# A change to a kernel

A Trainium2 kernel in Tile for eight cores. Each change is traced through the code before it is run; then its result is given, and at the end why.

## The inputs

From the reference program:

~~~python
D_MODEL = 1024
BATCH = 1
SEQ = 4096
DEPTH = 1
MIX_WIDTH = D_MODEL
A_WIDTH = MIX_WIDTH // 2
A_HEADS = 4
A_HEAD_DIM = A_WIDTH // A_HEADS
CHUNK = 128
CONV_K = 5
B_WIDTH = MIX_WIDTH - A_WIDTH
B_HEAD_DIM = 64
B_Q_HEADS = B_WIDTH // B_HEAD_DIM
B_KV_HEADS = 2
Q_PER_KV = B_Q_HEADS // B_KV_HEADS
WINDOW = 128
BLOCK = 128
N_BUCKETS = 32
MAX_DISTANCE = 128
EPS = 1e-6
NEG_INF = -1e30
IN_COLS = (2 * A_WIDTH + A_WIDTH + A_WIDTH + A_WIDTH + 4 * A_HEADS
           + B_WIDTH + 2 * B_KV_HEADS * B_HEAD_DIM + B_WIDTH)
kernel_name = 'hybrid_mlstm_swa_parallel_heads'
_drawn_inputs = setup_float32
def setup_float32(seed: int = 0) -> dict:
    key = jax.random.key(0)
    ks = jax.random.split(key, 12)
    f32 = jnp.float32
    x = jax.random.normal(ks[0], (BATCH, SEQ, D_MODEL), f32)
    norm_w = 1.0 + 0.02 * jax.random.normal(ks[1], (DEPTH, D_MODEL), f32)
    w_in = jax.random.normal(ks[2], (DEPTH, D_MODEL, IN_COLS), f32) * (D_MODEL ** -0.5)
    conv_w = jax.random.normal(ks[3], (DEPTH, CONV_K, 2 * A_WIDTH), f32) * (CONV_K ** -0.5)
    conv_b = 0.02 * jax.random.normal(ks[4], (DEPTH, 2 * A_WIDTH), f32)
    ig_b = 0.1 * jax.random.normal(ks[5], (DEPTH, 2 * A_HEADS), f32)
    fg_b = (jnp.tile(jnp.linspace(3.0, 6.0, A_HEADS, dtype=f32), 2)[None, :]
            + 0.1 * jax.random.normal(ks[6], (DEPTH, 2 * A_HEADS), f32))
    gate_b = jnp.concatenate([ig_b, fg_b], axis=-1)
    mhn_w = 1.0 + 0.02 * jax.random.normal(ks[7], (DEPTH, A_WIDTH), f32)
    sink = 0.5 * jax.random.normal(ks[8], (DEPTH, B_Q_HEADS), f32)
    rel_bias = 0.5 * jax.random.normal(ks[9], (N_BUCKETS, B_Q_HEADS), f32)
    w_out = jax.random.normal(ks[10], (DEPTH, MIX_WIDTH, D_MODEL), f32) * (MIX_WIDTH ** -0.5)
    final_norm_w = 1.0 + 0.02 * jax.random.normal(ks[11], (D_MODEL,), f32)
    return {'x': x, 'norm_w': norm_w, 'w_in': w_in, 'conv_w': conv_w, 'conv_b': conv_b,
            'gate_b': gate_b, 'mhn_w': mhn_w, 'sink': sink, 'rel_bias': rel_bias,
            'w_out': w_out, 'final_norm_w': final_norm_w}
def setup_float32(seed=0):
    import zlib
    import numpy as np
    out = dict(_drawn_inputs(seed))
    spreads = {}
    factors = {'norm_w': 3.337,
     'conv_b': 46.183,
     'mhn_w': 23.536,
     'sink': 64.0,
     'rel_bias': 3.081,
     'final_norm_w': 8.004}
    for name, (base, spread) in spreads.items():
        noise = np.random.default_rng([zlib.crc32(name.encode()), seed]).standard_normal(out[name].shape)
        drawn = base * np.exp(spread * noise) if base else spread * noise
        out[name] = jnp.asarray(drawn.astype(out[name].dtype))
    for name, factor in factors.items():
        out[name] = (out[name] * factor).astype(out[name].dtype)
    return out
def setup_inputs():
    return {k: jnp.asarray(v).astype(jnp.bfloat16) for k, v in setup_float32(0).items()}
~~~

## The kernel

This version passes the check below.

~~~python
import math
import ml_dtypes
import numpy as np
import concourse.bass as bass
import concourse.tile as tile
from concourse import mybir
from concourse.kernels.custom_comms.mesh import (
    tile_mesh_allgather_device,
    tile_mesh_alltoall_device,
)
F32 = mybir.dt.float32
BF = mybir.dt.bfloat16
AF = mybir.ActivationFunctionType
ALU = mybir.AluOpType
AX = mybir.AxisListType
GROUPS = [list(range(8))]
NEG = -1e30
EPS = 1e-6
LN2 = math.log(2.0)
LN_SCALE = -0.5 * math.log(128.0)
DBG = None
def input_shard_spec():
    return {}
def _bucket(rel):
    n = abs(rel)
    ret = 16 if rel > 0 else 0
    if n < 8:
        return ret + n
    starts = [8, 12, 16, 23, 32, 46, 64, 91]
    return ret + 7 + sum(1 for s in starts if n >= s)
def _consts():
    bf = np.zeros((128, 128 + 512 + 512 + 512 + 128), np.float32)
    bf[0, 1664:1792] = 1.0
    bf[64, 1664:1792] = 1.0
    bf[:, 0:128] = np.eye(128)
    s = np.arange(128)[:, None]
    t = np.arange(128)[None, :]
    bf[:, 128:640] = np.tile(np.where(s <= t, 0.0, NEG), (1, 4))
    bf[:, 640:1152] = np.tile(np.where(s >= t, 0.0, NEG), (1, 4))
    for d in range(512):
        rel = d - 255
        if d < 511 and abs(rel) <= 128:
            bf[_bucket(rel), 1152 + d] = 1.0
        else:
            bf[32, 1152 + d] = NEG
    f = np.zeros((128, 160), np.float32)
    f[:, 0:128] = np.eye(128)
    for p in range(128):
        half, q, r = p // 64, (p % 64) // 32, p % 32
        if r < 12:
            rep, h = r // 4, r % 4
            f[p, 128 + q * 4 + h] = 1.0
            if half == 0 and rep == 0:
                f[p, 136 + q * 4 + h] = 1.0
            f[p, 144] = -1.0 if rep >= 1 else 0.0
            f[p, 145] = -1.0 if rep >= 2 else 0.0
            f[p, 146 + (half * 8 + q * 4 + h) % 14] = 0.0
    g = np.zeros((128, 16), np.float32)
    for p in range(128):
        half, q, r = p // 64, (p % 64) // 32, p % 32
        if r < 12:
            g[p, half * 8 + q * 4 + r % 4] = 1.0
    f = np.concatenate([f[:, :146], g], axis=1)
    core = np.zeros((8, 128, 16), np.float32)
    for c in range(8):
        core[c, :, 0] = 1.0 if c > 0 else 0.0
        core[c, :, 1] = 1.0 if c < 7 else 0.0
        core[c, :, 2] = 0.0 if c > 0 else NEG
        core[c, :, 3] = 0.0 if c < 7 else NEG
        core[c, 0:32, 4 + c] = 1.0
        core[c, 32:64, 4 + 7 - c] = 1.0
        core[c, (c // 4) * 32 + c % 4, 12] = 1.0
        core[c, :, 13] = 1.0 if c < 4 else 0.0
        core[c, :, 14] = 0.0 if c < 4 else 1.0
    return bf.astype(ml_dtypes.bfloat16), f, core
def kernel(tc, ins, outs):
    nc = tc.nc
    cbf_np, cf_np, core_np = _consts()
    cbf_d = nc.inline_tensor(cbf_np, name="cbf")
    cf_d = nc.inline_tensor(cf_np, name="cf")
    core_d = nc.inline_tensor(core_np, name="corec")
    x = ins["x"][0]
    w_in = ins["w_in"][0]
    w_out = ins["w_out"][0]
    out = outs[0][0]
    import contextlib
    ET = mybir.EngineType
    es = contextlib.ExitStack()
    with es:
        cp = es.enter_context(tc.tile_pool(name="const", bufs=1, side="left"))
        pp = es.enter_context(tc.psum_pool(name="ps", bufs=1))
        dp = es.enter_context(tc.tile_pool(name="dr", bufs=1, space=bass.MemoryType.DRAM))
        e2s = contextlib.ExitStack()
        e2 = e2s.enter_context(tc.tile_pool(name="e2", bufs=1, side="left"))
        early = contextlib.ExitStack()
        ep = early.enter_context(tc.tile_pool(name="early", bufs=1, side="right"))
        es.enter_context(tc.manual_schedule(engines={ET.PE, ET.Activation, ET.DVE, ET.Pool}))
        NB = {"M": 4, "A": 2, "T": 1, "V": 1}
        def bank(shape, dt=F32, tag="M"):
            return pp.tile(shape, dt, tag=tag, name="bank" + tag, bufs=NB[tag])
        def dbg(name, ap):
            if DBG is None:
                return
            d = nc.dram_tensor(name, list(ap.shape), ap.dtype)
            nc.sync.dma_start(out=d[...], in_=ap)
            DBG[name] = 1
        clock = [0.0]
        def mm(out, lhsT, rhs, **kw):
            n = 1
            for d in rhs.shape[1:]:
                n *= d
            clock[0] += max(n, 56) / 1950.0
            return nc.tensor.matmul(out, lhsT, rhs, **kw)
        def tr(out, in_, idn):
            clock[0] += 0.066
            return nc.tensor.transpose(out, in_, idn)
        act = nc.scalar.activation
        vec = nc.vector
        flags = set()
        def need(flag):
            while flag not in flags:
                yield None
        def until(t):
            while clock[0] < t:
                yield None
        def run(streams, optional=()):
            st = [[0.0, n, g, r, True] for n, (g, r) in enumerate(streams)]
            st += [[0.0, 99 + n, g, r, False] for n, (g, r) in enumerate(optional)]
            now = 0.0
            while any(e[4] for e in st):
                progressed = False
                for e in sorted(st, key=lambda e: (e[0], e[1])):
                    try:
                        c = next(e[2])
                    except StopIteration:
                        st.remove(e)
                        progressed = True
                        break
                    if c is not None:
                        now = max(now, e[0])
                        e[0] += c / e[3]
                        progressed = True
                        break
                    e[0] = max(e[0], now + 1e-6)
                if not progressed:
                    clock[0] += 0.5
        pid = nc.sync.partition_id()
        xs = cp.tile([128, 6, 1024], BF, name="xs")
        for i in range(4):
            nc.sync.dma_start(out=xs[:, 1 + i, :], in_=x[bass.ds(pid * 512 + i * 128, 128), :])
        cbf = cp.tile([128, 1792], BF, name="cbf_s")
        cf = cp.tile([128, 162], F32, name="cf_s")
        pc = cp.tile([128, 16], F32, name="pc_s")
        prow = ep.tile([128, 128], BF, name="prow")
        nc.vector.memset(prow[:], 0.0)
        gb = cp.tile([128, 16], BF, name="gb")
        sinkb = cp.tile([128, 8], BF, name="sinkb")
        rb = cp.tile([64, 8], BF, name="rb")
        vec.memset(rb[:], 0.0)
        vec.memset(rb[32:33, :], 1.0)
        mhnb = cp.tile([128, 512], BF, name="mhnb")
        fnwb = cp.tile([128, 1024], BF, name="fnwb")
        nc.scalar.dma_start(out=cbf[:, 0:128], in_=cbf_d[:, 0:128])
        warm = cp.tile([128, 1], F32, name="warm")
        vec.memset(warm[:], 1.0)
        act(out=warm[:], in_=warm[:], func=AF.Exp)
        nc.gpsimd.dma_start(out=prow[0:40, :], in_=ins["conv_w"][0].rearrange("j (c p) -> (j c) p", p=128))
        nc.gpsimd.dma_start(out=prow[40:48, :], in_=ins["conv_b"][0].rearrange("(c p) -> c p", p=128))
        nc.gpsimd.dma_start(out=prow[48:56, :], in_=ins["norm_w"][0].rearrange("(c p) -> c p", p=128))
        nc.gpsimd.dma_start(out=rb[0:32, :], in_=ins["rel_bias"][:, :])
        def wload(c0, name="w", pool=e2, n=512, bufs=4):
            t = pool.tile([128, 8, n], BF, name=name, bufs=bufs)
            nc.sync.dma_start(out=t[:], in_=w_in[:, c0:c0 + n].rearrange("(k p) c -> p k c", p=128))
            return t
        wv = wload(1024)
        nc.sync.dma_start(out=cbf[:, 1152:1792], in_=cbf_d[:, 1152:1792])
        nc.sync.dma_start(out=cf[:], in_=cf_d[:, :])
        nc.sync.dma_start(out=pc[:], in_=core_d[bass.ds(pid, 1), :, :].rearrange("a p k -> (a p) k"))
        wg = wload(2560, "wg", ep, 16, 1)
        nc.sync.dma_start(out=xs[:, 0, :], in_=x[bass.ds((pid * 512 + 3968) % 4096, 128), :])
        nc.sync.dma_start(out=xs[:, 5, :], in_=x[bass.ds((pid * 512 + 512) % 4096, 128), :])
        nc.sync.dma_start(out=gb[:], in_=ins["gate_b"][0:1, :].to_broadcast([128, 16]))
        nc.sync.dma_start(out=sinkb[:], in_=ins["sink"][0:1, :].to_broadcast([128, 8]))
        wkvb = wload(3088, "wkvb", e2, 256, 1)
        wqb = wload(2576)
        ident = cbf[:, 0:128]
        identf = cf[:, 0:128]
        lnsc = cp.tile([128, 3], F32, name="lnsc")
        vec.memset(lnsc[:, 0:1], LN_SCALE - LN2)
        vec.memset(lnsc[:, 1:2], LN_SCALE - 2 * LN2)
        vec.memset(lnsc[:, 2:3], -LN2)
        onesf = cp.tile([64, 128], F32, name="onesf")
        vec.memset(onesf[:], 1.0)
        mhalf = cp.tile([128, 4], F32, name="mhalf")
        vec.memset(mhalf[:], -0.5)
        WG = ep.tile([128, 8, 128], BF, name="WG")
        vec.memset(WG[:], 0.0)
        LT = cp.tile([128, 512], BF, name="LT")
        vec.memset(LT[64:128, :], 1.0)
        LTc = cp.tile([128, 4, 128], BF, name="LTc")
        vec.memset(LTc[64:128, :, :], 1.0)
        RB = cp.tile([128, 512], BF, name="RB")
        vec.memset(RB[0:64, :], 1.0)
        vaug = cp.tile([128, 4, 4, 130], BF, name="vaug")
        vec.memset(vaug[:, :, :, 128:130], 1.0)
        z1 = ep.tile([64, 2], F32, name="z1")
        vec.memset(z1[:, 0:1], 0.0)
        vec.memset(z1[:, 1:2], 1.0)
        mo = cp.tile([64, 9], F32, name="mo")
        vec.memset(mo[:], 0.0)
        pprow = bank([128, 64], BF)
        tr(pprow[:], prow[0:64, :], cbf[0:64, 0:64])
        pcol = cp.tile([128, 64], F32, name="pcol")
        vec.tensor_copy(pcol[:], pprow[:])
        def rsqrt(dst, src, scale, eps):
            nc.gpsimd.tensor_scalar(out=dst, in0=src, scalar1=scale, scalar2=eps, op0=ALU.mult, op1=ALU.add)
            nc.gpsimd.tensor_tensor(out=dst, in0=dst, in1=mhalf[:, 0:dst.shape[1]], op=ALU.pow)
        ss = cp.tile([128, 6], F32, name="ss")
        rs = cp.tile([128, 6], F32, name="rs")
        hT = e2.tile([128, 8, 768], BF, name="hT")
        HM = 128
        hns = {}
        def norm_a(i):
            hn = ep.tile([128, 1024], BF, name="hn", bufs=4)
            hns[i] = hn
            act(out=hn[:], in_=xs[:, i, :], func=AF.Square, accum_out=ss[:, i:i + 1])
            rsqrt(rs[:, i:i + 1], ss[:, i:i + 1], 1.0 / 1024, EPS)
            if i == 0:
                vec.tensor_tensor(out=rs[:, 0:1], in0=rs[:, 0:1], in1=pc[:, 0:1], op=ALU.mult)
            if i == 5:
                vec.tensor_tensor(out=rs[:, 5:6], in0=rs[:, 5:6], in1=pc[:, 1:2], op=ALU.mult)
            vec.tensor_scalar(out=hn[:], in0=xs[:, i, :], scalar1=rs[:, i:i + 1], scalar2=None, op0=ALU.mult)
        def norm_b(i):
            pt = bank([128, 8, 128], BF, "A")
            for k in range(8):
                tr(pt[:, k, :], hns[i][:, k * 128:(k + 1) * 128], ident)
            vec.tensor_tensor(
                out=hT[:, :, i * 128:(i + 1) * 128], in0=pt[:],
                in1=pcol[:, 48:56].unsqueeze(2).to_broadcast([128, 8, 128]), op=ALU.mult)
        def vproj(c):
            pv = bank([128, 512])
            for k in range(8):
                mm(pv[:], hT[:, k, HM + c * 128:HM + (c + 1) * 128], wv[:, k, :], start=(k == 0), stop=(k == 7))
            act(out=vaug[:, c, :, 0:128], in_=pv[:].rearrange("p (h d) -> p h d", h=4), func=AF.Copy)
        diag = ep.tile([128, 40, 128], BF, name="diag")
        def diags(a, b):
            for i in range(a, b):
                ii = (i % 5) * 8 + (4, 5, 6, 7, 0, 1, 2, 3)[i // 5]
                nc.gpsimd.tensor_scalar(out=diag[:, ii, :], in0=ident, scalar1=pcol[:, ii:ii + 1], scalar2=0.0, op0=ALU.mult, op1=ALU.add)
        norm_a(1)
        norm_a(2)
        norm_b(1)
        norm_a(3)
        norm_b(2)
        norm_a(4)
        norm_b(3)
        diags(0, 20)
        vproj(0)
        prb = bank([8, 512])
        mm(prb[:], rb[:, 0:8], cbf[0:64, 1152:1664], start=True, stop=True)
        rbt = ep.tile([8, 512], BF, name="rbt")
        vec.tensor_copy(rbt[:], prb[:])
        tscr = dp.tile([8, 128, 512], BF, name="tscr")
        nc.sync.dma_start(out=tscr[:, :, :], in_=rbt[:].unsqueeze(1).to_broadcast([8, 128, 512]))
        wk = wload(512)
        Bm = cp.tile([128, 8, 384], BF, name="Bm")
        ta = tscr[:, :, :]
        nc.sync.dma_start(out=Bm[:], in_=bass.AP(ta.tensor, ta.offset + 127, [[511, 128], [65536, 8], [1, 384]]))
        wq = wload(0)
        nc.sync.dma_start(out=cbf[:, 128:1152], in_=cbf_d[:, 128:1152])
        nc.sync.dma_start(out=mhnb[:], in_=ins["mhn_w"][0:1, :].to_broadcast([128, 512]))
        nc.sync.dma_start(out=fnwb[:], in_=ins["final_norm_w"][:].unsqueeze(0).to_broadcast([128, 1024]))
        for half in range(2):
            for q in range(2):
                p0 = half * 64 + q * 32
                g0 = half * 8 + q * 4
                for r in range(3):
                    vec.tensor_copy(WG[:, :, p0 + r * 4:p0 + r * 4 + 4], wg[:, :, g0:g0 + 4])
        norm_b(4)
        norm_a(0)
        norm_a(5)
        diags(20, 40)
        gsel = cp.tile([128, 16], F32, name="gsel")
        vec.tensor_tensor(out=gsel[:], in0=gb[:], in1=cf[:, 146:162], op=ALU.mult)
        gbias = cp.tile([128, 1], F32, name="gbias")
        vec.tensor_reduce(out=gbias[:], in_=gsel[:], axis=AX.X, op=ALU.add)
        pg = bank([128, 512])
        for k in range(8):
            mm(pg[:], WG[:, k, :], hT[:, k, HM:HM + 512], start=(k == 0), stop=(k == 7))
        def rev(ap):
            return ap[:, ::-1]
        fv = ep.tile([128, 512], F32, name="fv")
        af = ep.tile([128, 512], F32, name="af")
        li = ep.tile([64, 512], F32, name="li")
        lf = ep.tile([64, 512], F32, name="lf")
        Fc = ep.tile([64, 512], F32, name="Fc")
        av = ep.tile([64, 512], F32, name="av")
        cm = ep.tile([64, 512], F32, name="cm")
        ab = cp.tile([64, 2], F32, name="ab")
        abg = cp.tile([64, 8, 2], F32, name="abg")
        def split3(outs_, v, n, tmp):
            t0 = ep.tile([64, n], BF, name="sp0" + tmp)
            e1 = ep.tile([64, n], F32, name="sp1" + tmp)
            t1 = ep.tile([64, n], BF, name="sp2" + tmp)
            c = n / 512.0
            vec.tensor_copy(t0[:], v)
            yield c
            vec.scalar_tensor_tensor(out=e1[:], in0=t0[:], scalar=cf[0:64, 144:145], in1=v, op0=ALU.mult, op1=ALU.add)
            yield c
            vec.tensor_copy(t1[:], e1[:])
            yield c
            for dst, a, b in outs_:
                vec.scalar_tensor_tensor(out=dst, in0=t1[a:b, :], scalar=cf[a:b, 145:146], in1=e1[a:b, :], op0=ALU.mult, op1=ALU.add)
                yield c
        vproj(1)
        act(out=fv[64:128, :], in_=pg[64:128, :], func=AF.Identity, bias=gbias[64:128, :])
        act(out=li[0:32, :], in_=pg[0:32, :], func=AF.Identity, bias=gbias[0:32, :])
        act(out=rev(li[32:64, :]), in_=pg[32:64, :], func=AF.Identity, bias=gbias[32:64, :])
        act(out=af[64:128, :], in_=fv[64:128, :], func=AF.Abs)
        act(out=af[64:128, :], in_=af[64:128, :], func=AF.Exp, scale=-1.0)
        act(out=af[64:128, :], in_=af[64:128, :], func=AF.Ln, bias=1.0)
        norm_b(0)
        norm_b(5)
        vproj(2)
        vproj(3)
        Mx = cp.tile([64, 513], F32, name="Mx")
        Mv = Mx[:, 1:513]
        Mc = Mx[:, 0:512:128]
        Me = Mx[:, 128:513:128]
        ddb = cp.tile([128, 8], F32, name="ddb")
        dlb = cp.tile([128, 8, 8], F32, name="dlb")
        Wt = cp.tile([128, 4, 2, 4], F32, name="Wt")
        FL = cp.tile([128, 4, 2, 4], F32, name="FL")
        def gate_chain():
            vec.scalar_tensor_tensor(out=lf[0:32, :], in0=fv[64:96, :], scalar=0.0, in1=af[64:96, :], op0=ALU.min, op1=ALU.subtract)
            vec.scalar_tensor_tensor(out=rev(lf[32:64, :]), in0=fv[96:128, :], scalar=0.0, in1=af[96:128, :], op0=ALU.min, op1=ALU.subtract)
            yield 1
            vec.tensor_tensor_scan(out=Fc[:], data0=z1[:, 1:2].to_broadcast([64, 512]), data1=lf[:], initial=0.0, op0=ALU.mult, op1=ALU.add)
            yield 1
            vec.tensor_tensor(out=av[:], in0=li[:], in1=Fc[:], op=ALU.subtract)
            vec.tensor_copy(ab[:, 1:2], Fc[:, 511:512])
            yield 1
            vec.tensor_tensor_scan(out=cm[:], data0=av[:], data1=z1[:, 0:1].to_broadcast([64, 512]), initial=-3.0e38, op0=ALU.max, op1=ALU.add)
            vec.tensor_copy(ab[:, 0:1], cm[:, 511:512])
            tile_mesh_allgather_device(tc, abg[:], ab[:], "R p f -> S p R f", replica_groups=GROUPS)
            t0 = clock[0]
            yield 1
            yield from split3([(LT[0:32, :], 0, 32), (rev(LT[32:64, :]), 32, 64)], av[:], 512, "w")
            yield from until(t0 + 10)
            abo = cp.tile([64, 8, 2], F32, name="abo")
            vec.tensor_copy(abo[0:32, :, :], abg[0:32, :, :])
            vec.tensor_copy(abo[32:64, ::-1, :], abg[32:64, :, :])
            vec.tensor_tensor_scan(out=mo[:, 1:9], data0=abo[:, :, 0], data1=abo[:, :, 1], initial=0.0, op0=ALU.max, op1=ALU.add)
            mo2 = cp.tile([64, 8], F32, name="mo2")
            vec.tensor_tensor(out=mo2[:], in0=mo[:, 0:8], in1=pc[0:64, 4:12], op=ALU.mult)
            vec.tensor_reduce(out=Mx[:, 0:1], in_=mo2[:], axis=AX.X, op=ALU.add)
            vec.tensor_scalar(out=Mx[:, 1:513], in0=cm[:], scalar1=Mx[:, 0:1], scalar2=None, op0=ALU.max)
            yield 1
            dd = cp.tile([64, 8], F32, name="dd")
            vec.tensor_tensor(out=dd[:], in0=mo[:, 0:8], in1=abo[:, :, 1], op=ALU.add)
            vec.tensor_tensor(out=dd[:], in0=dd[:], in1=mo[:, 1:9], op=ALU.subtract)
            dl = cp.tile([64, 8], F32, name="dl")
            vec.tensor_tensor(out=dl[:, 0:4], in0=Mc, in1=Me, op=ALU.subtract)
            vec.tensor_scalar(out=dl[:, 4:8], in0=Mc, scalar1=-1.0, scalar2=Mx[:, 0:1], op0=ALU.mult, op1=ALU.add)
            act(out=dd[:], in_=dd[:], func=AF.Exp)
            act(out=dl[:], in_=dl[:], func=AF.Exp)
            yield 1
            TW = ep.tile([128, 512], F32, name="TW")
            for a, b in ((0, 32), (32, 64)):
                f = rev if a else (lambda t: t)
                vec.tensor_tensor(
                    out=f(TW[a:b, :]).rearrange("p (c t) -> p c t", c=4), in0=av[a:b, :].rearrange("p (c t) -> p c t", c=4),
                    in1=Me[a:b, :].unsqueeze(2).to_broadcast([32, 4, 128]), op=ALU.subtract)
                yield 1
                vec.tensor_tensor(out=f(TW[64 + a:64 + b, :]), in0=Fc[a:b, :], in1=Mv[a:b, :], op=ALU.add)
                yield 1
            vec.tensor_scalar(out=dd[:], in0=dd[:], scalar1=pc[0:64, 12:13], scalar2=None, op0=ALU.mult)
            dlm = cp.tile([64, 8, 8], F32, name="dlm")
            vec.tensor_tensor(
                out=dlm[:], in0=dl[:].unsqueeze(1).to_broadcast([64, 8, 8]),
                in1=cf[0:64, 136:144].unsqueeze(2).to_broadcast([64, 8, 8]), op=ALU.mult)
            yield 1
            ptw = bank([128, 4, 128])
            for c in range(4):
                tr(ptw[:, c, :], TW[:, c * 128:(c + 1) * 128], identf)
            pdl = bank([128, 72])
            mm(pdl[:, 0:64], onesf[:], dlm[:].rearrange("p a b -> p (a b)"), start=True, stop=True)
            mm(pdl[:, 64:72], onesf[:], dd[:], start=True, stop=True)
            pv4 = ptw[:].rearrange("p c (g r) -> p c g r", r=32)
            for q in range(2):
                act(out=Wt[:, :, q, :], in_=pv4[:, :, q, 0:4], func=AF.Exp, bias=lnsc[:, 0:1])
                act(out=FL[:, :, q, :], in_=pv4[:, :, 2 + q, 0:4], func=AF.Exp, scale=-1.0)
            vec.tensor_copy(dlb[:].rearrange("p a b -> p (a b)"), pdl[:, 0:64])
            vec.tensor_copy(ddb[:], pdl[:, 64:72])
            flags.add("weights")
            yield 2
            nM = ep.tile([64, 512], F32, name="nM")
            vec.tensor_scalar(out=nM[:], in0=Mv, scalar1=-1.0, scalar2=None, op0=ALU.mult)
            yield 1
            yield from split3([(RB[64:96, :], 0, 32), (rev(RB[96:128, :]), 32, 64)], nM[:], 512, "w")
            Mcs = cp.tile([64, 4], BF, name="Mcs")
            yield from split3([(Mcs[0:32, :], 0, 32), (rev(Mcs[32:64, :]), 32, 64)], Mc, 4, "c")
            vec.tensor_copy(LTc[0:64, :, :], Mcs[:].unsqueeze(2).to_broadcast([64, 4, 128]))
            flags.add("gates")
            yield 1
        kbT = cp.tile([128, 768], BF, name="kbT")
        vb = cp.tile([128, 6, 2, 64], BF, name="vb")
        qbT = cp.tile([128, 4, 512], BF, name="qbT")
        negt = cp.tile([128, 2, 128], BF, name="negt")
        sinkf = cp.tile([128, 8], F32, name="sinkf")
        nsink = cp.tile([128, 8], F32, name="nsink")
        def attn_proj():
            for half in range(2):
                pq = bank([128, 384])
                for k in range(8):
                    mm(pq[:], wkvb[:, k, 0:128], hT[:, k, half * 384:(half + 1) * 384], start=(k == 0), stop=(k == 7))
                act(out=kbT[:, half * 384:(half + 1) * 384], in_=pq[:], func=AF.Copy)
                yield 1.6
            for ct in range(4):
                pq = bank([128, 512])
                for k in range(8):
                    mm(pq[:], wqb[:, k, ct * 128:(ct + 1) * 128], hT[:, k, HM:HM + 512], start=(k == 0), stop=(k == 7))
                for e in range(2):
                    g, j = (2 * ct + e) // 4, (2 * ct + e) % 4
                    act(out=qbT[g * 64:(g + 1) * 64, j, :], in_=pq[e * 64:(e + 1) * 64, :], func=AF.Copy, scale=0.125)
                yield 2.1
            for i in range(6):
                pq = bank([128, 128])
                for k in range(8):
                    mm(pq[:], hT[:, k, i * 128:(i + 1) * 128], wkvb[:, k, 128:256], start=(k == 0), stop=(k == 7))
                vec.tensor_copy(vb[:, i, :, :], pq[:].rearrange("p (g d) -> p g d", g=2))
                yield 0.5
            for e in range(2):
                vec.tensor_copy(negt[:, e, :], pc[:, 2 + e:3 + e].to_broadcast([128, 128]))
            vec.tensor_scalar(out=sinkf[:], in0=sinkb[:], scalar1=LN2, scalar2=None, op0=ALU.add)
            vec.tensor_scalar(out=nsink[:], in0=sinkb[:], scalar1=-1.0, scalar2=None, op0=ALU.mult)
            yield 0.1
        chain = gate_chain()
        run([(attn_proj(), 1.0)], [(chain, 1.0)])
        qkT = cp.tile([128, 8, 512], BF, name="qkT")
        def conv(ct, pre):
            pcv = bank([128, 512])
            for j in range(5):
                mm(pcv[:], diag[:, j * 8 + ct, :], pre[:, j:j + 512], start=(j == 0), stop=False)
            mm(pcv[:], prow[:, :], ident[:, 40 + ct:41 + ct].to_broadcast([128, 512]), start=False, stop=True)
            th = ep.tile([128, 512], F32, name="thc", bufs=2)
            act(out=th[:], in_=pcv[:], func=AF.Tanh, scale=0.5)
            vec.scalar_tensor_tensor(out=qkT[:, ct, :], in0=th[:], scalar=1.0, in1=pcv[:], op0=ALU.add, op1=ALU.mult)
        def qk_proj():
            prev = None
            for ct in (4, 5, 6, 7, 0, 1, 2, 3):
                wt = wq if ct < 4 else wk
                w0 = (ct % 4) * 128
                pre = ep.tile([128, 516], BF, name="qkpre", bufs=3)
                for half in range(2):
                    pq = bank([128, 258])
                    for k in range(8):
                        mm(pq[:], wt[:, k, w0:w0 + 128], hT[:, k, 126 + half * 258:126 + (half + 1) * 258], start=(k == 0), stop=(k == 7))
                    act(out=pre[:, half * 258:(half + 1) * 258], in_=pq[:], func=AF.Copy)
                    yield 1.06
                if prev is not None:
                    conv(*prev)
                    if prev[0] == 7:
                        flags.add("kconv")
                    yield 1.56
                prev = (ct, pre)
            conv(*prev)
            yield 1.56
        wp = cp
        yb = cp.tile([128, 4, 512], BF, name="yb")
        def attention():
            live = {}
            blk = {}
            pts = {}
            for t in range(18):
                if t < 16:
                    b, j = t // 4, t % 4
                    if j == 0:
                        blk[b] = (wp.tile([128, 8], F32, name="nm", bufs=2), wp.tile([128, 8], F32, name="sm", bufs=2))
                    nm, sm = blk[b]
                    Ps = []
                    for g in range(2):
                        gs = slice(g * 64, (g + 1) * 64)
                        h = g * 4 + j
                        ps = bank([128, 384], F32, "A")
                        edge = b in (0, 3)
                        mm(ps[:], qbT[gs, j, b * 128:(b + 1) * 128], kbT[gs, b * 128:b * 128 + 384], start=True, stop=not edge)
                        if edge:
                            e0 = 0 if b == 0 else 256
                            mm(ps[:, e0:e0 + 128], cbf[gs, 1664:1792], negt[gs, 0 if b == 0 else 1, :], start=False, stop=True)
                        sb = wp.tile([128, 384], F32, name="sb", bufs=3)
                        vec.tensor_tensor_reduce(out=sb[:], in0=ps[:], in1=Bm[:, h, :], scale=-1.0, scalar=nsink[:, h:h + 1], op0=ALU.add, op1=ALU.min, accum_out=nm[:, h:h + 1])
                        P = wp.tile([128, 384], BF, name="P", bufs=4)
                        act(out=P[:], in_=sb[:], func=AF.Exp, bias=nm[:, h:h + 1], scale=-1.0, accum_out=sm[:, h:h + 1])
                        Ps.append(P)
                    live[t] = Ps
                yield 0.33
                if 1 <= t <= 16:
                    pT = bank([128, 2, 3, 128], BF, "T")
                    for g in range(2):
                        for kt in range(3):
                            tr(pT[:, g, kt, :], live[t - 1][g][:, kt * 128:(kt + 1) * 128], ident)
                    PTb = wp.tile([128, 2, 3, 128], BF, name="PTb", bufs=2)
                    if t % 3 == 0:
                        act(out=PTb[:], in_=pT[:], func=AF.Copy)
                    else:
                        vec.tensor_copy(PTb[:], pT[:])
                    pts[t - 1] = PTb
                yield 0.33
                if t >= 2:
                    b, j = (t - 2) // 4, (t - 2) % 4
                    if j == 0:
                        pv = bank([128, 8, 64], F32, "V")
                    for g in range(2):
                        for kt in range(3):
                            mm(pv[:, g * 4 + j, :], pts[t - 2][:, g, kt, :], vb[:, b + kt, g, :], start=(kt == 0), stop=(kt == 2))
                    if j == 3:
                        nm, sm = blk[b]
                        esk = wp.tile([128, 8], F32, name="esk", bufs=2)
                        vec.tensor_tensor(out=esk[:], in0=sinkf[:], in1=nm[:], op=ALU.add)
                        act(out=esk[:], in_=esk[:], func=AF.Exp)
                        rd = wp.tile([128, 8], F32, name="rd", bufs=2)
                        vec.scalar_tensor_tensor(out=rd[:], in0=sm[:], scalar=2.0, in1=esk[:], op0=ALU.mult, op1=ALU.add)
                        vec.reciprocal(out=rd[:], in_=rd[:])
                        vec.tensor_tensor(
                            out=yb[:, b, :].rearrange("p (h d) -> p h d", h=8), in0=pv[:],
                            in1=rd[:].unsqueeze(2).to_broadcast([128, 8, 64]), op=ALU.mult)
                        flags.add(("yb", b))
                yield 0.33
        kw = cp.tile([128, 2, 4, 4, 128], BF, name="kw")
        Lst = cp.tile([128, 8, 4, 130], BF, name="Lst")
        Cin = cp.tile([128, 8, 130], BF, name="Cin")
        Sst = cp.tile([128, 8, 130], BF, name="Sst")
        exch = []
        def states():
            vec.memset(Sst[:, :, 128:130], 0.0)
            yield from need("kconv")
            yield from need("weights")
            for hp in range(2):
                pk = bank([128, 2, 4, 128], BF)
                for hh in range(2):
                    for c in range(4):
                        tr(pk[:, hh, c, :], qkT[:, 4 + hp * 2 + hh, c * 128:(c + 1) * 128], ident)
                yield 0.5
                for hh in range(2):
                    for d in range(2):
                        h = hp * 2 + hh
                        vec.tensor_tensor(
                            out=kw[:, d, h, :, :], in0=pk[:, hh, :, :],
                            in1=Wt[:, :, d, h].unsqueeze(2).to_broadcast([128, 4, 128]), op=ALU.mult)
                    yield 0.5
            for h in range(4):
                for d in range(2):
                    hd = d * 4 + h
                    order = (0, 1, 2, 3) if d == 0 else (3, 2, 1, 0)
                    pu = [bank([128, 2, 256]) for _ in range(2)]
                    for i, c in enumerate(order):
                        mm(pu[i // 2][:, i % 2, 0:129], kw[:, d, h, c, :], vaug[:, c, h, 0:129], start=True, stop=True)
                    prev = None
                    for i, c in enumerate(order):
                        u = pu[i // 2][:, i % 2, 0:129]
                        dst = Sst[:, hd, 0:129] if i == 3 else Lst[:, hd, order[i + 1], 0:129]
                        if i == 0:
                            act(out=dst, in_=u, func=AF.Copy)
                        else:
                            vec.scalar_tensor_tensor(out=dst, in0=prev, scalar=dlb[:, hd, i:i + 1], in1=u, op0=ALU.mult, op1=ALU.add)
                        prev = dst
                    yield 0.6
            Sx = cp.tile([128, 8, 130], BF, name="Sx")
            tile_mesh_alltoall_device(tc, Sx[:], Sst[:], replica_groups=GROUPS)
            exch.append((Sx, clock[0] + 11))
            yield 0.1
        attn = attention()
        run([(qk_proj(), 1.0), (chain, 1.2), (states(), 0.5)], [(attn, 0.3)])
        early.close()
        wo = wload(1536)
        wz = wload(2048)
        wzb = wload(3344)
        wt_o = []
        for half in range(2):
            t = cp.tile([128, 8, 512], BF, name="wout%d" % half)
            nc.sync.dma_start(out=t[:], in_=w_out[:, half * 512:(half + 1) * 512].rearrange("(k p) c -> p k c", p=128))
            wt_o.append(t)
        mp = es.enter_context(tc.tile_pool(name="mid", bufs=1, side="right", reuse_waits="tile"))
        to = mp.tile([128, 4, 512], BF, name="to")
        sza = mp.tile([128, 4, 512], BF, name="sza")
        szb = mp.tile([128, 4, 512], BF, name="szb")
        PT = mp.tile([128, 8, 512], BF, name="PT")
        qsl = mp.tile([128, 8, 512], BF, name="qsl")
        def gates_out():
            vec.tensor_scalar(out=mhnb[:], in0=mhnb[:], scalar1=0.5, scalar2=None, op0=ALU.mult)
            for wt, dst in ((wo, to), (wz, sza), (wzb, szb)):
                for c in range(4):
                    pz = bank([128, 512])
                    for k in range(8):
                        mm(pz[:], hT[:, k, HM + c * 128:HM + (c + 1) * 128], wt[:, k, :], start=(k == 0), stop=(k == 7))
                    if dst is to:
                        act(out=to[:, c, :], in_=pz[:], func=AF.Tanh, scale=0.5)
                    else:
                        th = mp.tile([128, 512], F32, name="th", bufs=2)
                        act(out=th[:], in_=pz[:], func=AF.Tanh, scale=0.5)
                        vec.scalar_tensor_tensor(out=dst[:, c, :], in0=th[:], scalar=1.0, in1=pz[:], op0=ALU.add, op1=ALU.mult)
                        if dst is sza:
                            nc.gpsimd.tensor_tensor(out=sza[:, c, :], in0=sza[:, c, :], in1=mhnb[:], op=ALU.mult)
                    yield 2.1
        def scan():
            Sx, t0 = exch[0]
            yield from until(t0)
            G = mp.tile([128, 9, 130], F32, name="G")
            vec.memset(G[:, 0, :], 0.0)
            vec.tensor_scalar(out=G[:, 1:9, :], in0=Sx[:], scalar1=pc[:, 13:14], scalar2=None, op0=ALU.mult)
            vec.scalar_tensor_tensor(out=G[:, 1:9, :], in0=Sx[:, ::-1, :], scalar=pc[:, 14:15], in1=G[:, 1:9, :], op0=ALU.mult, op1=ALU.add)
            yield 1
            for i in range(7):
                vec.scalar_tensor_tensor(out=G[:, i + 1, :], in0=G[:, i, :], scalar=ddb[:, i:i + 1], in1=G[:, i + 1, :], op0=ALU.mult, op1=ALU.add)
                yield 0.5
            Cs = mp.tile([128, 8, 130], BF, name="Cs")
            vec.tensor_scalar(out=Cs[:], in0=G[:, 0:8, :], scalar1=pc[:, 13:14], scalar2=None, op0=ALU.mult)
            vec.scalar_tensor_tensor(out=Cs[:], in0=G[:, 7::-1, :], scalar=pc[:, 14:15], in1=Cs[:], op0=ALU.mult, op1=ALU.add)
            tile_mesh_alltoall_device(tc, Cin[:], Cs[:], replica_groups=GROUPS)
            exch.append(clock[0] + 11)
            yield 0.5
        def decays():
            def rt(hd):
                t = mp.tile([128, 512], BF, name="RT", bufs=2)
                vec.tensor_scalar(out=t[:], in0=RB[:], scalar1=cf[:, 128 + hd:129 + hd], scalar2=None, op0=ALU.mult)
                return t
            order = [(h, d) for h in range(4) for d in range(2)]
            nxt = rt(0)
            late = []
            for n, (h, d) in enumerate(order):
                hd = d * 4 + h
                if d == 0:
                    pqk = bank([128, 512])
                    for c in range(4):
                        mm(pqk[:, c * 128:(c + 1) * 128], qkT[:, 4 + h, c * 128:(c + 1) * 128], qkT[:, h, c * 128:(c + 1) * 128], start=True, stop=True)
                    qk = mp.tile([128, 512], BF, name="qk", bufs=2)
                    act(out=qk[:], in_=pqk[:], func=AF.Copy)
                RT = nxt
                pe = bank([128, 512])
                mm(pe[:], ident, cbf[:, 128 + d * 512:640 + d * 512], start=True, stop=False, skip_group_check=True)
                for c in range(4):
                    sl = slice(c * 128, (c + 1) * 128)
                    mm(pe[:, sl], LT[:, sl], RT[:, sl], start=False, stop=True, skip_group_check=True)
                E = mp.tile([128, 512], BF, name="E", bufs=2)
                act(out=E[:], in_=pe[:], func=AF.Exp, bias=lnsc[:, 1:2])
                for f in late:
                    f()
                late = []
                if n < 7:
                    h1, d1 = order[n + 1]
                    nxt = rt(d1 * 4 + h1)
                yield 0.7
                pl = bank([128, 512])
                for c in range(4):
                    sl = slice(c * 128, (c + 1) * 128)
                    mm(pl[:, sl], LTc[:, c, :], RT[:, sl], start=True, stop=True)
                El = mp.tile([128, 512], BF, name="El", bufs=2)
                act(out=El[:], in_=pl[:], func=AF.Exp, bias=lnsc[:, 2:3])
                vec.tensor_tensor(out=PT[:, hd, :], in0=E[:], in1=qk[:], op=ALU.mult)
                late.append(lambda El=El, hd=hd, h=h: vec.tensor_tensor(out=qsl[:, hd, :], in0=El[:], in1=qkT[:, h, :], op=ALU.mult))
                yield 0.4
            for f in late:
                f()
            flags.add("decays")
        def merge(b):
            for hd in range(8):
                i = b if hd < 4 else 3 - b
                if i:
                    t = Lst[:, hd, b, 0:129]
                    vec.scalar_tensor_tensor(out=t, in0=Cin[:, hd, 0:129], scalar=dlb[:, hd, 4 + i:5 + i], in1=t, op0=ALU.mult, op1=ALU.add)
                    if hd % 2:
                        yield 0.3
        yas = {}
        def mlstm():
            yield from need("decays")
            while len(exch) < 2:
                yield None
            yield from until(exch[1])
            for b in range(4):
                yield from merge(b)
                nmr = []
                den = mp.tile([128, 2, 4], F32, name="den", bufs=2)
                for d in range(2):
                    for hp in range(2):
                        pn = bank([128, 2, 256], F32, "M" if hp else "A")
                        for hh in range(2):
                            h = hp * 2 + hh
                            hd = d * 4 + h
                            o = pn[:, hh, 0:129]
                            first = b == (0 if d == 0 else 3)
                            st = Cin[:, hd, 0:129] if first else Lst[:, hd, b, 0:129]
                            mm(o, PT[:, hd, b * 128:(b + 1) * 128], vaug[:, b, h, 0:129], start=True, stop=False)
                            mm(o, qsl[:, hd, b * 128:(b + 1) * 128], st, start=False, stop=True)
                        vec.tensor_copy(den[:, d, hp * 2:hp * 2 + 2], pn[:, :, 128])
                        nmr.append(pn)
                    yield 0.6
                rden = mp.tile([128, 2, 4], F32, name="rden", bufs=2)
                vec.scalar_tensor_tensor(out=den[:], in0=den[:], scalar=-1.0, in1=den[:], op0=ALU.mult, op1=ALU.max)
                vec.tensor_tensor(out=den[:], in0=den[:], in1=FL[:, b, :, :], op=ALU.max)
                vec.reciprocal(out=rden[:], in_=den[:])
                hs = mp.tile([128, 4, 128], BF, name="hs", bufs=2)
                for h in range(4):
                    tf = mp.tile([128, 128], F32, name="tf", bufs=2)
                    act(out=tf[:], in_=nmr[h // 2][:, h % 2, 0:128], func=AF.Copy, scale=rden[:, 0, h:h + 1])
                    vec.scalar_tensor_tensor(out=hs[:, h, :], in0=nmr[2 + h // 2][:, h % 2, 0:128], scalar=rden[:, 1, h:h + 1], in1=tf[:], op0=ALU.mult, op1=ALU.add)
                yield 0.6
                h2 = mp.tile([128, 4, 128], BF, name="h2", bufs=2)
                vec.scalar_tensor_tensor(out=h2[:].rearrange("p h d -> p (h d)"), in0=to[:, b, :], scalar=1.0, in1=hs[:].rearrange("p h d -> p (h d)"), op0=ALU.add, op1=ALU.mult)
                sq = mp.tile([128, 4], F32, name="sq", bufs=2)
                for h in range(4):
                    jk = mp.tile([128, 128], BF, name="jk", bufs=2)
                    act(out=jk[:], in_=h2[:, h, :], func=AF.Square, accum_out=sq[:, h:h + 1])
                rh = mp.tile([128, 4], F32, name="rh", bufs=2)
                rsqrt(rh[:], sq[:], 1.0 / 128, 4.0 * EPS)
                yield 0.6
                vec.tensor_tensor(out=h2[:], in0=h2[:], in1=rh[:].unsqueeze(2).to_broadcast([128, 4, 128]), op=ALU.mult)
                ya = sza[:, b, :]
                vec.tensor_tensor(out=ya, in0=h2[:].rearrange("p h d -> p (h d)"), in1=sza[:, b, :], op=ALU.mult)
                yas[b] = ya
                flags.add(("ya", b))
                yield 0.6
        def outputs():
            for b in range(4):
                yield from need(("ya", b))
                vec.tensor_tensor(out=yb[:, b, :], in0=yb[:, b, :], in1=szb[:, b, :], op=ALU.mult)
                py = bank([128, 8, 128], BF, "T")
                for k in range(4):
                    tr(py[:, 4 + k, :], yb[:, b, k * 128:(k + 1) * 128], ident)
                yield 0.3
                for k in range(4):
                    tr(py[:, k, :], yas[b][:, k * 128:(k + 1) * 128], ident)
                yT = wp2.tile([128, 8, 128], BF, name="yT")
                act(out=yT[:], in_=py[:], func=AF.Copy)
                yield 0.3
                r = wp2.tile([128, 1024], F32, name="r")
                fs = wp2.tile([128, 1], F32, name="fs")
                for half in range(2):
                    po = bank([128, 512], F32, ("V", "M")[half])
                    for k in range(8):
                        mm(po[:], yT[:, k, :], wt_o[half][:, k, :], start=(k == 0), stop=(k == 7))
                    vec.tensor_tensor(out=r[:, half * 512:(half + 1) * 512], in0=po[:], in1=xs[:, 1 + b, half * 512:(half + 1) * 512], op=ALU.add)
                    yield 2.1
                mine = wp2.tile([128, 1024], BF, name="mine")
                act(out=mine[:], in_=r[:], func=AF.Square, accum_out=fs[:])
                fr = wp2.tile([128, 1], F32, name="fr")
                rsqrt(fr[:], fs[:], 1.0 / 1024, EPS)
                yield 0.2
                vec.scalar_tensor_tensor(out=mine[:], in0=r[:], scalar=fr[:], in1=fnwb[:], op0=ALU.mult, op1=ALU.mult)
                every = lp.tile([128, 8, 1024], BF, name="every", bufs=2)
                tile_mesh_allgather_device(tc, every[:], mine[:], "R p f -> S p R f", replica_groups=GROUPS)
                nc.sync.dma_start(
                    out=out[:, :].rearrange("(r b p) f -> b p r f", r=8, b=4)[b], in_=every[:])
                yield 0.2
        ml = mlstm()
        run([(gates_out(), 1.0), (attn, 0.45), (decays(), 0.4), (scan(), 1.0), (ml, 0.5)])
        e2s.close()
        lp = es.enter_context(tc.tile_pool(name="late", bufs=1, side="left", reuse_waits="tile"))
        wp2 = es.enter_context(tc.tile_pool(name="work", bufs=2, side="left", reuse_waits="tile"))
        run([(outputs(), 1.0)])
~~~

## The check

Each version is built for the chip and then run in the instruction-level simulator with its race detector on. The run must end, and the outputs must be finite and agree with the reference within bounds. A version can fail by a data race, a semaphore race, a deadlock, NaN or inf, wrong values, a read of memory that it has not written, or a refusal by the build. The simulator fills memory that was never written with NaN and refuses most reads of bytes that still belong to an earlier tile. Tile gives a tile its slot at its first write; tiles of one tag take their slots in the order in which the code first writes them, while other ready work may be reordered; a deadlock over slots is found when the kernel is built. The race detector takes semaphore waits and drains, with what follows from them, as order. Queue order serves between TensorE's matmuls and transposes, except in the row-tile case below; on another engine it does not order a compute instruction's write after an earlier compute instruction's read, whatever the distance. It also counts as data races, when nothing orders them, two engines on one PSUM bank and 32-partition quadrant, reads included; two matmuls from different row tiles of one tiling mode into one bank and quadrant; and two Pool instructions in which different Q7 cores both read or both write the same 16 partitions, the cores being counted from each operand's start partition. A wait on an engine's compute instruction covers its earlier compute instructions. Most reads of SBUF or PSUM bytes last written under another tensor's name are refused, padding included.

## Change 1, to the kernel above

~~~diff
--- before.py
+++ after.py
@@ -501,7 +501,7 @@
                         for kt in range(3):
                             tr(pT[:, g, kt, :], live[t - 1][g][:, kt * 128:(kt + 1) * 128], ident)
                     PTb = wp.tile([128, 2, 3, 128], BF, name="PTb", bufs=2)
-                    if t % 3 == 0:
+                    if t % 2 == 0:
                         act(out=PTb[:], in_=pT[:], func=AF.Copy)
                     else:
                         vec.tensor_copy(PTb[:], pT[:])
@@ -571,7 +571,7 @@
             exch.append((Sx, clock[0] + 11))
             yield 0.1
         attn = attention()
-        run([(qk_proj(), 1.0), (chain, 1.2), (states(), 0.5)], [(attn, 0.3)])
+        run([(qk_proj(), 1.0), (chain, 1.2), (states(), 1.0)], [(attn, 0.25)])
         early.close()
         wo = wload(1536)
         wz = wload(2048)
@@ -608,14 +608,14 @@
             yield from until(t0)
             G = mp.tile([128, 9, 130], F32, name="G")
             vec.memset(G[:, 0, :], 0.0)
-            vec.tensor_scalar(out=G[:, 1:9, :], in0=Sx[:], scalar1=pc[:, 13:14], scalar2=None, op0=ALU.mult)
+            act(out=G[:, 1:9, :], in_=Sx[:], func=AF.Copy, scale=pc[:, 13:14])
             vec.scalar_tensor_tensor(out=G[:, 1:9, :], in0=Sx[:, ::-1, :], scalar=pc[:, 14:15], in1=G[:, 1:9, :], op0=ALU.mult, op1=ALU.add)
             yield 1
             for i in range(7):
                 vec.scalar_tensor_tensor(out=G[:, i + 1, :], in0=G[:, i, :], scalar=ddb[:, i:i + 1], in1=G[:, i + 1, :], op0=ALU.mult, op1=ALU.add)
                 yield 0.5
             Cs = mp.tile([128, 8, 130], BF, name="Cs")
-            vec.tensor_scalar(out=Cs[:], in0=G[:, 0:8, :], scalar1=pc[:, 13:14], scalar2=None, op0=ALU.mult)
+            act(out=Cs[:], in_=G[:, 0:8, :], func=AF.Copy, scale=pc[:, 13:14])
             vec.scalar_tensor_tensor(out=Cs[:], in0=G[:, 7::-1, :], scalar=pc[:, 14:15], in1=Cs[:], op0=ALU.mult, op1=ALU.add)
             tile_mesh_alltoall_device(tc, Cin[:], Cs[:], replica_groups=GROUPS)
             exch.append(clock[0] + 11)
@@ -718,43 +718,56 @@
                 ya = sza[:, b, :]
                 vec.tensor_tensor(out=ya, in0=h2[:].rearrange("p h d -> p (h d)"), in1=sza[:, b, :], op=ALU.mult)
                 yas[b] = ya
+                nc.gpsimd.tensor_tensor(out=yb[:, b, :], in0=yb[:, b, :], in1=szb[:, b, :], op=ALU.mult)
                 flags.add(("ya", b))
                 yield 0.6
         def outputs():
-            for b in range(4):
+            yT, rr, mines = {}, {}, {}
+            def pre(b):
                 yield from need(("ya", b))
-                vec.tensor_tensor(out=yb[:, b, :], in0=yb[:, b, :], in1=szb[:, b, :], op=ALU.mult)
                 py = bank([128, 8, 128], BF, "T")
                 for k in range(4):
                     tr(py[:, 4 + k, :], yb[:, b, k * 128:(k + 1) * 128], ident)
-                yield 0.3
                 for k in range(4):
                     tr(py[:, k, :], yas[b][:, k * 128:(k + 1) * 128], ident)
-                yT = wp2.tile([128, 8, 128], BF, name="yT")
-                act(out=yT[:], in_=py[:], func=AF.Copy)
-                yield 0.3
-                r = wp2.tile([128, 1024], F32, name="r")
-                fs = wp2.tile([128, 1], F32, name="fs")
-                for half in range(2):
-                    po = bank([128, 512], F32, ("V", "M")[half])
-                    for k in range(8):
-                        mm(po[:], yT[:, k, :], wt_o[half][:, k, :], start=(k == 0), stop=(k == 7))
-                    vec.tensor_tensor(out=r[:, half * 512:(half + 1) * 512], in0=po[:], in1=xs[:, 1 + b, half * 512:(half + 1) * 512], op=ALU.add)
-                    yield 2.1
-                mine = wp2.tile([128, 1024], BF, name="mine")
-                act(out=mine[:], in_=r[:], func=AF.Square, accum_out=fs[:])
-                fr = wp2.tile([128, 1], F32, name="fr")
-                rsqrt(fr[:], fs[:], 1.0 / 1024, EPS)
-                yield 0.2
-                vec.scalar_tensor_tensor(out=mine[:], in0=r[:], scalar=fr[:], in1=fnwb[:], op0=ALU.mult, op1=ALU.mult)
+                yT[b] = wp2.tile([128, 8, 128], BF, name="yT")
+                act(out=yT[b][:], in_=py[:], func=AF.Copy)
+                yield 0.5
+            def main(b, half):
+                if half == 0:
+                    rr[b] = wp2.tile([128, 1024], F32, name="r")
+                r = rr[b]
+                po = bank([128, 512], F32, ("V", "M")[half])
+                for k in range(8):
+                    mm(po[:], yT[b][:, k, :], wt_o[half][:, k, :], start=(k == 0), stop=(k == 7))
+                vec.tensor_tensor(out=r[:, half * 512:(half + 1) * 512], in0=po[:], in1=xs[:, 1 + b, half * 512:(half + 1) * 512], op=ALU.add)
+                if half == 1:
+                    fs = wp2.tile([128, 1], F32, name="fs")
+                    mines[b] = (wp2.tile([128, 1024], BF, name="mine"), wp2.tile([128, 1], F32, name="fr"))
+                    act(out=mines[b][0][:], in_=r[:], func=AF.Square, accum_out=fs[:])
+                    rsqrt(mines[b][1][:], fs[:], 1.0 / 1024, EPS)
+                yield 2.1
+            def post(b):
+                mine, fr = mines[b]
+                vec.scalar_tensor_tensor(out=mine[:], in0=rr[b][:], scalar=fr[:], in1=fnwb[:], op0=ALU.mult, op1=ALU.mult)
                 every = lp.tile([128, 8, 1024], BF, name="every", bufs=2)
                 tile_mesh_allgather_device(tc, every[:], mine[:], "R p f -> S p R f", replica_groups=GROUPS)
                 nc.sync.dma_start(
                     out=out[:, :].rearrange("(r b p) f -> b p r f", r=8, b=4)[b], in_=every[:])
                 yield 0.2
+            yield from pre(0)
+            for b in range(4):
+                yield from main(b, 0)
+                if b:
+                    yield from post(b - 1)
+                if b < 3:
+                    yield from pre(b + 1)
+                yield from main(b, 1)
+            yield from post(3)
         ml = mlstm()
-        run([(gates_out(), 1.0), (attn, 0.45), (decays(), 0.4), (scan(), 1.0), (ml, 0.5)])
+        gout = gates_out()
+        run([(attn, 0.45), (decays(), 0.45), (scan(), 1.0), (gout, 0.6)], [(ml, 1.0)])
         e2s.close()
         lp = es.enter_context(tc.tile_pool(name="late", bufs=1, side="left", reuse_waits="tile"))
         wp2 = es.enter_context(tc.tile_pool(name="work", bufs=2, side="left", reuse_waits="tile"))
-        run([(outputs(), 1.0)])
+        run([(outputs(), 1.0), (ml, 1.0)])
~~~

### Trace

1. Hunks in order.
- `t % 3` becomes `t % 2`: the engine that evacuates `pT` (tag T) into `PTb`.
- The `run` with `qk_proj()`: `states()` goes from 0.5 to 1.0, `attn` from 0.3 to 0.25.
- `scan`: two `vec.tensor_scalar` become `act(... AF.Copy, scale=pc[:, 13:14])` on `G`, `Sx`, `Cs`.
- `mlstm`: a new Pool multiply, `yb[:, b, :]` by `szb[:, b, :]`, just before the flag `("ya", b)`.
- `outputs`: split into `pre`, `main`, `post`; tags T, V, M; pool `wp2`.
- Last runs: `gout` at 0.6, `decays` at 0.45, `ml` optional at 1.0, and `ml` again in the last `run`.

2. Evacuation of `pT`. Both branches write all of `PTb`, with `bufs=2`, and read the same bank. ScalarE and VectorE can both read PSUM, and `pT` is written by TensorE before either. Only the engine changes, so this closes at `pts[t - 1] = PTb`.

3. `act(out=G[:, 1:9, :], in_=Sx[:], ..., scale=pc[:, 13:14])`. The shapes are [128, 8, 130] on both sides. The Trainium skill's ScalarE page allows a scale that is a per-partition [128,1] pointer, and F32 out of BF in is plain conversion. `G[:, 0, :]` still comes from the memset. The next VectorE line reads `G[:, 1:9, :]` across engines, an edge that Tile's tracking of accesses supplies. `Cs` has the same form. Legal.

4. `outputs` by slots. The order is pre0, main(0,0), pre1, main(0,1), main(1,0), post0, pre2, main(1,1), and so on. `yT` has two slots: yT[1] is written while yT[0] is live, and yT[2] comes after main(0,1), the last reader of yT[0]. `r` has two slots: r[1] starts before post(0) and r[2] after it. `mine` follows the same rhythm. V and M each take one bank per block and are read at once by the add into `r`. No hold closes into a cycle here.

5. Banks of tag A between `attn` and `ml`. `ml` holds one A tile across a yield, while `attn` takes two per step for t < 16, so an interleaving could put a `ps` behind a held `pn` on the in-order PE. When does each happen? This needs the schedule of `run`, in its own time units.

6. First run. In `qk_proj`, conv(7) falls at 15.28 (four pairs of halves, three convs, then tile 0) and the end at 29.44. `states()` resumes then at the time it kept while waiting, that of the `attn` step before, about 14.5: six yields of 0.5, eight of 0.6, so its alltoall is issued near 22.3. The chain was ahead already, since `weights` needs about five cost units at rate 1.2. `attn` steps every 0.33 / 0.25 = 1.32, so about 23 steps are done by 29.44 and step 23 is next (t=7, its third part).

7. Second run. `attn` steps every 0.733. The first part of t=15 is step 45, 22 steps on: 16.1. `decays` costs 8 × 1.1 = 8.8 at 0.45, so `flags.add("decays")` runs at about 19.6.

8. The other gate of `ml`. About 8.8 of clock passes between the first alltoall and the end of the first run, so `until(t0)` in `scan` clears near 0. Then 1 + 7 × 0.5 brings the second alltoall to about 4.5. Another 11 of clock at roughly 1.4 per unit clears near 12. So `decays` decides, and `ml` starts at about 19.6. The last A bank of `attn` is at 16.1, so the suspicion of step 5 goes away by three units.

9. M banks. `pn` of d=0 is held for about 1.2 units; `gout` takes an M bank every 2.1 / 0.6 = 3.5 units. At most one falls between, against four slots. Closed.

10. The new Pool line: `nc.gpsimd.tensor_tensor(out=yb[:, b, :], in0=yb[:, b, :], in1=szb[:, b, :], op=ALU.mult)`. All operands are in SBUF, so Pool may take them. Who writes `szb`? Only `gates_out`, through `dst[:, c, :]` in the third entry of `((wo, to), (wz, sza), (wzb, szb))`. Steps 0 to 3 write `to`, 4 to 7 `sza`, 8 to 11 `szb`.

11. Times of `gout` at 3.5 per step: `to` at 0 to 10.5, `sza` at 14, 17.5, 21, 24.5, and `szb` at 28, 31.5, 35, 38.5.

12. Times of `ml` at rate 1.0. Block 0: `merge(0)` yields twice 0.3 (hd 5 and 7), then 0.6 four times before the last part: 19.6 + 0.6 + 2.4 = 22.6. Block 1: 23.2 + 1.2 + 2.4 = 26.8. Block 2: 27.4 + 3.6 = 31.0. Block 3: 31.6 + 0.6 + 2.4 = 34.6.

13. Compare. `to` and `sza` are in time: block 0 reads `sza[:, 0, :]` at 22.6 against 14, block 3 at 34.6 against 24.5. For `szb` every block is early: 22.6 against 28, 26.8 against 31.5, 31.0 against 35, 34.6 against 38.5. For block 0 the tile `szb` has had no write at all when the Pool read is traced.

14. Does a gate hold `ml` back? It waits for `need("decays")`, for `len(exch) < 2` and for `until(exch[1])`; none names `gout`. Being optional only means that `run` may end without it; the pick is by `(e[0], e[1])`, so `ml` advances as its time comes. The margin is 5.4 units for block 0, more than the rounding in steps 6 to 8.

15. Could Tile still order the read after the write? Dependencies follow the traced order, and in that order the Pool read precedes the DVE write; the write would become a write after a read. In the old code the product stood in `outputs`, run after all of `gates_out` had finished, and that placement was the only guard.

16. What the read meets. `szb` lies in pool `mid` on the right, opened after `early.close()` with `reuse_waits="tile"`, so its bytes were never written under that name: they hold NaN or an earlier tile's data. `szb` also has no slot before its first write, so the build might stop there instead; how it words that is not on the printed lines.

17. Weighing. The read of `szb` before any write is fixed by the traced order and present on every schedule; the other hunks close. The forecast is a read of unwritten memory, with a build-time stop over the slotless tile as the lesser possibility.

Verdict before the run: it reads memory that it has not written, or goes out of bounds (chance of passing: 5 in 100).

### Result

The version read memory that it had not written, or went out of bounds.

~~~text
concourse.bass_interp.WorkerFailure: Worker process crashed during simulation: 1 (exit code 1), 2 (exit code 1), 3 (exit code 1), 4 (exit code 1), 5 (exit code 1), 6 (exit code 1), 7 (exit code 1), 8 (exit code 1)
Worker 1 raised RuntimeError: Attempt to read data for sbuf tensor szb_1223 (id: 160) accessed memory that's potentially conflicting with
- diag_182 (line 245, id: 35)
(The other workers' errors are in this exception's `raised`, and on stderr.)
~~~

## Trying a fix

Steps 10 to 16 found it: szb_1223 is the tile that the new Pool multiply in `mlstm` reads before `gates_out` writes it. Its bytes still belong to diag_182, the closed pool's `diag`. The multiply must follow all of `gates_out` and `attn`; `pre(b)` in the last run does.

~~~diff
--- before.py
+++ after.py
@@ -719,5 +719,4 @@
                 vec.tensor_tensor(out=ya, in0=h2[:].rearrange("p h d -> p (h d)"), in1=sza[:, b, :], op=ALU.mult)
                 yas[b] = ya
-                nc.gpsimd.tensor_tensor(out=yb[:, b, :], in0=yb[:, b, :], in1=szb[:, b, :], op=ALU.mult)
                 flags.add(("ya", b))
                 yield 0.6
@@ -726,4 +725,5 @@
             def pre(b):
                 yield from need(("ya", b))
+                nc.gpsimd.tensor_tensor(out=yb[:, b, :], in0=yb[:, b, :], in1=szb[:, b, :], op=ALU.mult)
                 py = bank([128, 8, 128], BF, "T")
                 for k in range(4):
~~~

`gout` and `attn` are both required streams of the second run, so every block of `szb` and `yb` is traced as written before `pre(b)` multiplies them. The transposes follow the product in traced order. No tile or bank is added. The remaining risk is a fault in a block after the first that the stop hid, or in the interleaved output part; by steps 4, 9 and 13 the slots and the `sza` reads hold. Chance of passing: 88 in 100.

The patched version passed the check.

The patch cures the fault: the product stays on Pool but is traced after its operands, in simulation only, since the patched version was not run on a chip. It gives up placing that product within `mlstm`. "The multiply must follow all of `gates_out` and `attn`" is too strong: each product needs only its own block of `szb` and `yb`. The reads of `to` and `sza` in `mlstm` still rest on the rates alone; flags from `gates_out` would guard them.

## Why change 1 failed

The rule comes from Tile's tracking: dependencies follow traced order, so a read traced before the write of its operand is never made to wait for it; the later write waits for the read. Before the change the order of the `run` calls protected the product, since `outputs` ran after `gates_out` had ended. A chip would be harmed: stale bytes would enter `yb`, and so `out`.

The trace in hindsight. Steps 10 to 13 decided it: the sole writer of `szb`, then its four times against the four reads, which recount correctly. Step 15 names the right guard. Step 5 counts too few in "`ml` holds one A tile across a yield". Both d=0 and d=1 allot an A bank for hp=0, and `nmr` is read after the second `yield 0.6`, so two A banks, the whole tag, are held there; by the recounted times `attn` has taken its last A bank by 16.1, so nothing follows from it. The result settles step 16's doubt: the build did not stop over the slot, and the bytes were an earlier tile's, not NaN. The patched version's pass agrees with steps 4 and 9 on the slots and banks.

To carry over. When a read moves from a later `run` into a stream interleaved with its operand's producer, compute both emission times from the rates, and look for a `need` flag that the producer sets after its write.
